# A change to a kernel

A Trainium2 kernel in raw Bass. Each change is traced through the code before it is run; then its result is given, and at the end why.

## The inputs

From the reference program:

~~~python
D_MODEL = 1024
BATCH = 1
SEQ = 128
DEPTH = 2
DEC_BATCH = 1
DEC_SEQ = 512
PAST_LEN = 128
GRID_W = 64
N_HEADS = 16
N_KV_HEADS = 4
HEAD_DIM = D_MODEL // N_HEADS
AXIS_DIM = HEAD_DIM // 2
ROPE_THETA = 10000.0
Q_BLOCK = 128
N_ATTN_LAYERS = (DEPTH + 1) // 2
N_CONV_LAYERS = DEPTH // 2
CONV_W = 3
PEER_HEADS = 8
N_KEYS = 128
N_EXPERTS = N_KEYS * N_KEYS
D_KEY = 256
D_KEY_HALF = D_KEY // 2
PEER_TOPK = 16
TOK_BLOCK = 128
N_MOD = 6
EPS = 1e-6
kernel_name = "hybrid_dit_gqa_shortconv_peer_step"
_drawn_inputs = setup_inputs
def setup_inputs(seed: int = 0) -> dict:
    key = jax.random.key(seed)
    ks = jax.random.split(key, 24)
    f32 = jnp.float32
    D = D_MODEL
    nrm = lambda k, shape, s: jax.random.normal(k, shape, f32) * s
    qkv_cols = (N_HEADS + 2 * N_KV_HEADS) * HEAD_DIM
    return {
        "x_prompt": nrm(ks[0], (BATCH, SEQ, D), 1.0),
        "x_sample": nrm(ks[1], (DEC_BATCH, DEC_SEQ, D), 1.0),
        "cache_k": nrm(ks[2], (DEC_BATCH, N_ATTN_LAYERS, PAST_LEN, N_KV_HEADS, HEAD_DIM), 1.0),
        "cache_v": nrm(ks[3], (DEC_BATCH, N_ATTN_LAYERS, PAST_LEN, N_KV_HEADS, HEAD_DIM), 1.0),
        "c": nrm(ks[4], (DEC_BATCH, D), 1.0),
        "c_ctx": nrm(ks[5], (D,), 1.0),
        "w_ada": nrm(ks[6], (DEPTH, D, N_MOD * D), 0.5 * D ** -0.5),
        "b_ada": nrm(ks[7], (DEPTH, N_MOD * D), 0.02),
        "norm_mix": 1.0 + nrm(ks[8], (DEPTH, D), 0.02),
        "norm_ffn": 1.0 + nrm(ks[9], (DEPTH, D), 0.02),
        "norm_final": 1.0 + nrm(ks[10], (D,), 0.02),
        "w_qkv": nrm(ks[11], (N_ATTN_LAYERS, D, qkv_cols), D ** -0.5),
        "q_gain": 1.0 + nrm(ks[12], (N_ATTN_LAYERS, HEAD_DIM), 0.02),
        "k_gain": 1.0 + nrm(ks[13], (N_ATTN_LAYERS, HEAD_DIM), 0.02),
        "w_o": nrm(ks[14], (N_ATTN_LAYERS, N_HEADS * HEAD_DIM, D), (N_HEADS * HEAD_DIM) ** -0.5),
        "w_bcx": nrm(ks[15], (N_CONV_LAYERS, D, 3 * D), D ** -0.5),
        "conv_w": nrm(ks[16], (N_CONV_LAYERS, CONV_W, D), CONV_W ** -0.5),
        "conv_b": nrm(ks[17], (N_CONV_LAYERS, D), 0.02),
        "w_conv_out": nrm(ks[18], (N_CONV_LAYERS, D, D), D ** -0.5),
        "w_pq": nrm(ks[19], (DEPTH, D, PEER_HEADS * D_KEY), D ** -0.5),
        "sub_keys": nrm(ks[20], (DEPTH, PEER_HEADS, 2, N_KEYS, D_KEY_HALF), D_KEY_HALF ** -0.5),
        "u_exp": nrm(ks[21], (DEPTH, N_EXPERTS, D), D ** -0.5),
        "v_exp": nrm(ks[22], (DEPTH, N_EXPERTS, D), PEER_HEADS ** -0.5),
    }
def setup_inputs(seed=0):
    import zlib
    import numpy as np
    out = dict(_drawn_inputs(seed))
    spreads = {}
    factors = {'cache_k': 5.233,
     'cache_v': 4.45,
     'norm_mix': 2.99,
     'norm_ffn': 4.348,
     'norm_final': 8.329,
     'q_gain': 8.0,
     'k_gain': 2.833,
     'conv_b': 27.588}
    for name, (base, spread) in spreads.items():
        noise = np.random.default_rng([zlib.crc32(name.encode()), seed]).standard_normal(out[name].shape)
        drawn = base * np.exp(spread * noise) if base else spread * noise
        out[name] = __import__('jax').numpy.asarray(drawn.astype(out[name].dtype))
    for name, factor in factors.items():
        out[name] = (out[name] * factor).astype(out[name].dtype)
    return out
~~~

## The kernel

This version passes the check below. Parts that the changes do not touch are left out, as marked.

~~~python
import math
import numpy as np
import concourse.bass as bass
from concourse import mybir
P = 128
ALU = mybir.AluOpType
ACT = mybir.ActivationFunctionType
F32 = mybir.dt.float32
F32R = mybir.dt.float32r
U32 = mybir.dt.uint32
AX_X = mybir.AxisListType.X
D = 1024
DJ = D // P
NS = 512
NP = 128
NT = NS + NP
# ... lines 17 to 20 left out
PH, NKEY, TOPK = 8, 128, 16
# ... lines 22 to 41 left out
_raw = _split = _proj = 0
for _name, _n in STREAM:
    RAW_AT[_name], SPLIT_AT[_name], PROJ_AT[_name] = _raw, _split, _proj
    _raw += _n
    _split += 0 if _name.startswith("ada") else _n
    _proj += 0 if _name.startswith(("ada", "dense")) else _n
RING = 6
PAIRS = DEPTH * N_ADA // 2
PAIR_0 = N_FIRST // 2
QKV_PAIR = {k: (PAIR_0 + k - 2,) for k in range(2, N_QKV)}
WO_PAIR = {k: (PAIR_0 + 10 + 2 * k, PAIR_0 + 11 + 2 * k) for k in range(7)}
BCX_PAIR = {k: (PAIR_0 + 24 + k - 2,) for k in range(2, 18)}
PAIR_BANK = (7, 6)
SLOT_TILE = (0, TT - 1, 1, 2, 3)
ROUTE_STEPS = 26
ROUTE_SPAN = ((0, 1), (11, 28), (28, 45), (45, 68), (68, 91))
EXP_AT = {9: 0, 25: 1, 42: 2, 65: 3, 88: 4}
PICKS_AT = {12: 0, 46: 1, 69: 2, 92: 3}
def _spread(a, b, k):
    return [a + (b - a) * i // k for i in range(k)]
def tile_of(g):
    return (NG + 4 * g) // P
def token_of(g):
    return (NG + 4 * g) % P
QUAD_BLOCK = _spread(13, 45, (P - NG) // 4) + _spread(47, 70, 32) + _spread(70, 93, 32) + _spread(93, 119, 32)
QUADS_AT = [[g for g in range(NQ) if QUAD_BLOCK[g] == n] for n in range(NB_E)]
# ... lines 68 to 73 stand in the diff
                u_exp, v_exp, u_blocks, v_blocks, g_dram, ge_dram, x_dram, yT, k_new, v_new):
    off = [16512]
    def sb(name, shape, dt, at=None):
        size = int(np.prod(shape[1:])) * 4
        if at is None:
            at = off[0]
            off[0] += size
        return nc.alloc_sbuf_tensor_at(name, shape, dt, offset=at), at
    X, at_X = sb("X", [P, DJ, NT], F32)
    H, at_H = sb("H", [P, DJ, NT], F32)
    HH, at_HH = sb("HH", [P, DJ, NT], F32R)
    HL, _ = sb("HL", [P, DJ, NT], F32R)
    BIG, at_BIG = sb("BIG", [P, HC, NT], F32)
    RW, _ = sb("RW", [P, RAW, DJ, P], F32)
    SH, _ = sb("SH", [P, 2, DJ, P], F32R)
    SL, _ = sb("SL", [P, 2, DJ, P], F32R)
    SK, at_SK = sb("SK", [P, HC, NKEY], F32)
    CO, _ = sb("CO", [P, C_ALL], F32)
    CAND, at_CAND = sb("CAND", [P, PH, TOPK, TOPK], F32)
    WK, at_WK = sb("WK", [P, HC, NKEY], F32)
    HTOK, at_HTOK = sb("HTOK", [P, D], F32)
    ACC, _ = sb("ACC", [P, D], F32)
    small, _ = sb("small", [P, 768], F32)
    at_small = [off[0] - 3072]
    def tiny(name, n, dt=F32, shape=None):
        t, _ = sb(name, shape or [P, n], dt, at=at_small[0])
        at_small[0] += 32 * -(-n // 8)
        return t
    CS = tiny("CS", 16, shape=[P, DJ, 2])
    M = tiny("M", 192, shape=[P, DEPTH, N_ADA, 2])
    GS = tiny("GS", 64, shape=[P, DEPTH, 2, DJ, 2])
    BA = tiny("BA", 96, shape=[P, DEPTH, N_ADA])
    GN = tiny("GN", 40, shape=[P, 5, DJ])
    HG = tiny("HG", 10)
    CV = tiny("CV", 32, shape=[P, DJ, 4])
    EP = tiny("EP", 1)
    MX = tiny("MX", 2)
    NB = tiny("NB", 2)
    RS = tiny("RS", 2)
# ... lines 113 to 116 left out
    V16, _ = sb("V16", [P, HC, TOPK], F32)
    I16, _ = sb("I16", [P, HC, TOPK], U32)
    TS, _ = sb("TS", [P, PH, TOPK], F32)
    PO, _ = sb("PO", [P, PH, TOPK], U32)
    AB, _ = sb("AB", [P, 2, PICKS], U32)
    ABF, _ = sb("ABF", [P, 2, PICKS], F32)
    I12, _ = sb("I12", [P, 2, PICKS], F32)
    EI, _ = sb("EI", [P, NPICK], U32)
    G, _ = sb("G", [P, PH, TOPK], F32)
    AA, _ = sb("AA", [P, NPICK], F32)
    WW, _ = sb("WW", [P, NPICK], F32)
    MR, _ = sb("MR", [P, 2, 2 * P], F32)
    CS4, _ = sb("CS4", [P, DJ, 32], F32)
    AW = [sb(f"AW{k}", [P, 2, DJ, P], F32, at=at)[0] for k, at in enumerate((at_HTOK, at_SK))]
    QB, _ = sb("QB", [P, 2, NT], F32, at=at_CAND)
    SC, _ = sb("SC", [P, TT, HC, NKEY], F32, at=at_BIG)
    ROWS = [sb(f"ROWS{k}", [P, D], F32, at=at_BIG + k * D * 4 if k < 4 else at_SK + (k - 4) * D * 4)[0]
            for k in range(RING)]
    GT, _ = sb("GT", [P, 2, NKEY, TG], F32, at=at_X)
    OH, _ = sb("OH", [P, 2, 2, 4, P], F32, at=at_H)
    PK, _ = sb("PK", [P, 2, 3, P], F32, at=at_H + 8192)
    GE, _ = sb("GE", [P, 4, NS], F32, at=at_H + 8192 + 3072)
    EQ, _ = sb("EQ", [P, PICKS, TOPK], F32, at=at_WK)
    GB = [sb(f"GB{k}", [P, NTG, GROUP, TG], F32, at=at)[0] for k, at in enumerate((at_BIG + 16384, at_HH))]
    GL, _ = sb("GL", [P, 4, NS], F32, at=at_BIG + 32768)
    WH, _ = sb("WH", [P, 4, NS], F32R, at=at_CAND)
    WL, _ = sb("WL", [P, 4, NS], F32R, at=at_WK)
    SQ, _ = sb("SQ", [P, 2, NT], F32, at=at_H)
    RN, _ = sb("RN", [P, 2, NT], F32, at=at_H + 2 * NT * 4)
    TR, _ = sb("TR", [P, 2, NS], F32, at=at_H + 4 * NT * 4)
    PR = [sb(f"PR{k}", [P, 2, NT], F32, at=at_H + at * NT * 4)[0] for k, at in enumerate((1, 5))]
    PT, _ = sb("PT", [P, 2, NT], F32, at=at_H + 3 * NT * 4)
    KC, _ = sb("KC", [P, 2, P], F32, at=at_CAND)
    VC, _ = sb("VC", [P, 2 * P], F32, at=at_CAND + 1024)
    SQR, _ = sb("SQR", [P, 3, NT], F32, at=at_WK)
    HH2, _ = sb("HH2", [P, DJ, NT], F32R, at=at_BIG + DJ * NT * 4)
    HL2, _ = sb("HL2", [P, DJ, NT], F32R, at=at_H)
# ... lines 154 to 160 stand in the diff
        return PSf[:, par * 1024:par * 1024 + NT]
    def at_var(n):
        return 2048 if n % 2 else 0
    def ps_halves(par):
        return PS[:, 2 * par:2 * par + 2, 0:NT // 2]
    def halves(ap):
        return ap.rearrange("p (b n) -> p b n", b=2)
    PIECES = ((NS, NT, 0), (0, NT // 2, 1), (NT // 2, NS, 1))
# ... lines 169 to 174 stand in the diff
    SEL = CO[:, C_SEL:C_SEL + 2]
    FOLD = CO[:, C_SEL:C_SEL + NG]
    COS, SIN = CO[:, C_COS:C_COS + NS], CO[:, C_SIN:C_SIN + NS]
    sem = nc.alloc_semaphore
    x_in, small_in, const_in, cache_in = sem("x_in"), sem("small_in"), sem("const_in"), sem("cache_in")
    sk_in = sem("sk_in")
    raw_in = [sem(f"raw_in{k}") for k in range(RAW)]
    raw_used = sem("raw_used")
    hi_done = sem("hi_done")
    proj_done = sem("proj_done")
    evac_done = sem("evac_done")
    eps_done, cs_done, mod_done = sem("eps_done"), sem("cs_done"), sem("mod_done")
# ... lines 187 to 192 stand in the diff
        sem(n) for n in ("hsq_done", "hvar_done", "hrt_done", "hq_done", "hrot_done", "hrope_done"))
    score_done, nb_done, exp_done, p_done, pt_done, ptc_done, pv_done, o_done = (
        sem(n) for n in ("score_done", "nb_done", "exp_done", "p_done", "pt_done",
                         "ptc_done", "pv_done", "o_done"))
    oh_done = sem("oh_done")
    act_lo, conv_hi, conv_lo = sem("act_lo"), sem("conv_hi"), sem("conv_lo")
    vt_ps, vt_done = sem("vt_ps"), sem("vt_done")
    sc_ps, sc_done = sem("sc_ps"), sem("sc_done")
    x_saved, x_back = sem("x_saved"), sem("x_back")
    ht_ps = sem("ht_ps")
    sm_in, sm_out = sem("sm_in"), sem("sm_out")
    ei_done = sem("ei_done")
    few_in, rows_free = sem("few_in"), sem("rows_free")
    few_copied, few_ps, few_done = sem("few_copied"), sem("few_ps"), sem("few_done")
    fold_ready, folded = sem("fold_ready"), sem("folded")
    row_in = [sem(f"row_in{k}") for k in range(RING)]
    rows_asked = sem("rows_asked")
    row_used = sem("row_used")
    a_done, g_done, acc_done, yt_done, peer_done = (
        sem(n) for n in ("a_done", "g_done", "acc_done", "yt_done", "peer_done"))
    y_done, out_done = sem("y_done"), sem("out_done")
    pick_ready, pick_ps, pick_done = sem("pick_ready"), sem("pick_ps"), sem("pick_done")
    oh_eq, oh_ready = sem("oh_eq"), sem("oh_ready")
    gq_done = sem("gq_done")
    gt_done = sem("gt_done")
    gw_done = [sem(f"gw_done{k}") for k in range(2)]
# ... lines 219 to 236 left out
    def squares_of(n, j):
        return SQR[:, j % 3] if n else H[:, j]
# ... lines 239 to 241 left out
    def _(sp):
        sp.dma_start(CS[:], cond).then_inc(small_in, 16)
        sp.dma_start(BA[:], bada).then_inc(small_in, 16)
        sp.dma_start(GN[:], gains).then_inc(small_in, 16)
# ... lines 246 to 262 left out
        sp.dma_start(CO[:, 0:C_COS], consts[:, 0:C_COS]).then_inc(const_in, 16)
        sp.dma_start(X[:], xT).then_inc(x_in, 16)
        for c in range(RAW, N_FIRST):
            chunk(c)
        def save_x(l):
            sp.wait_ge(xn_done, (2 * l + 2) * DJ)
            sp.dma_start(x_dram, X[:]).then_inc(x_saved, 16)
        def experts(l):
# ... lines 271 to 311 left out
            for n in range(NB_E):
# ... lines 313 to 320 left out
                if n == NB_E - 16:
                    sp.dma_start(X[:], x_dram).then_inc(x_back, 16)
        for k in range(N_QKV):
            chunk(RAW_AT["qkv"] + k)
            if k == 3:
                sp.dma_start(CO[:, C_COS:], consts[:, C_COS:]).then_inc(axes_in, 16)
# ... lines 327 to 401 left out
    def _(pe):
        mm = nc.tensor.matmul
        def modulation(name, first=0, end=N_ADA):
            g0, n0 = RAW_AT[name] // RAW, 0
            def rows(i, h):
# ... lines 407 to 409 left out
                for j in range(DJ):
                    g = j % 4
                    last = mm(PSf[32 * g:32 * g + 32, 2560 + h * 1024:2816 + h * 1024].rearrange(
                        "p (k n) -> p k n", k=2), CS4[:, j], RW[:, 2 * h:2 * h + 2, j], start=(j < 4), stop=(j >= 4))
                last.then_inc(raw_used, 2)
            def turn(i, h):
                pe.wait_ge(row_copied, i * 2 + (n0 + h + 3))
                for k in range(2):
                    last = mm(PSf[:, bass.ds(i * (2 * RAW) + (6 * 512 + 4 * h + 2 * k), 2)],
                              MR[:, h, k * P:(k + 1) * P], SEL, start=True, stop=True)
                last.then_inc(row_turned, 1)
            i0, i1 = first // RAW, end // RAW
# ... lines 422 to 424 left out
            with pe.Fori(i0 + 1, i1) as i:
                rows(i, 0)
                turn(i - 1, 1)
                rows(i, 1)
                turn(i, 0)
            turn(i1 - 1, 1)
        def pair_rows(i, place=0):
            n, at = i - PAIR_0, PAIR_BANK[place] * 512
            pe.wait_ge(aw_in[n % 2], 16 * (n // 2 + 1))
            pe.wait_ge(row_copied, 2 + i - 1)
            for j in range(DJ):
                g = j % 4
                last = mm(PSf[32 * g:32 * g + 32, at:at + 256].rearrange("p (k n) -> p k n", k=2),
                          CS4[:, j], AW[n % 2][:, :, j], start=(j < 4), stop=(j >= 4))
            last.then_inc(aw_used, 1)
        def pair_turn(i, first):
            pe.wait_ge(row_copied, 2 + i + 1)
            for k in range(2):
                at = 3840 + 4 * (i - first) + 2 * k
                last = mm(PSf[:, at:at + 2], MR[:, i % 2, k * P:(k + 1) * P], SEL, start=True, stop=True)
            last.then_inc(row_turned, 1)
        def pairs_at(table, k):
            first = min(p for t in table.values() for p in t)
            for i in table.get(k - 1, ()):
                pair_turn(i, first)
            for place, i in enumerate(table.get(k, ())):
# ... lines 451 to 466 stand in the diff
                    st, sp_ = (j == 0 and n == 0), (j == DJ - 1 and n == 2)
                    for b in range(2):
                        last = mm(PS[:, 2 * (k % 2) + b, 0:NT // 2], w[:, k % 2, j],
                                  a[:, j, b * (NT // 2):(b + 1) * (NT // 2)], start=st, stop=sp_)
            return last
        def first_products(name, ready, base, hi=HH, lo=HL):
            for k in range(2):
                wait_chunk(PROJ_AT[name], RAW_AT[name], k)
            for j in range(DJ):
                pe.wait_ge(ready, base + j + 1)
                for k in range(2):
                    for n, (w, a) in enumerate(((SH, hi), (SH, lo), (SL, hi))):
                        st, sp_ = (j == 0 and n == 0), (j == DJ - 1 and n == 2)
                        for b in range(2):
                            last = mm(PS[:, 2 * k + b, 0:NT // 2], w[:, k, j],
                                      a[:, j, b * (NT // 2):(b + 1) * (NT // 2)], start=st, stop=sp_)
                    if j == DJ - 1:
                        last.then_inc(proj_done, 1)
        def wait_chunk(s, raw, k):
            pe.wait_ge(raw_used, raw + k + 1)
            pe.wait_ge(evac_done, s + k + 1)
        def project(name, first, n, hi=HH, lo=HL, norm=None, pairs={}):
            for k in range(first, n):
                if pairs:
                    pairs_at(pairs, k)
                wait_chunk(PROJ_AT[name], RAW_AT[name], k)
                chunk_product(k, hi, lo).then_inc(proj_done, 1)
                if norm is not None and k >= 2:
                    variance(norm, k - 2)
# ... lines 496 to 501 stand in the diff
        pe.wait_ge(const_in, 16)
        pe.wait_ge(cs_done, 1)
# ... lines 504 to 509 stand in the diff
            pe.wait_ge(hsq_done, c + 1)
            if c > 0:
                pe.wait_ge(hrt_done, c)
            for b in range(2):
                last = mm(PS[:, 4 + b, 0:NT // 2], HEADM, SQ[:, c % 2, b * (NT // 2):(b + 1) * (NT // 2)],
                          start=True, stop=True)
            last.then_inc(hvar_done, 1)
        def swap_axes(c):
            pe.wait_ge(hq_done, c + 1)
            if c > 0:
                pe.wait_ge(hrope_done, c)
            mm(PS[:, 6], SWAP, BIG[:, c, 0:NS], start=True, stop=True).then_inc(hrot_done, 1)
        def turn_values(m):
            pe.wait_ge(evac_done, 2 + 10 + m + 1)
            for t in range(TT):
                last = nc.tensor.transpose(PSf[:, m * 1024 + t * P:m * 1024 + (t + 1) * P],
                                           BIG[:, 12 + m, t * P:(t + 1) * P], ID)
            last.then_inc(vt_ps, 1)
        for k in range(1, N_QKV):
            if k > 1:
                pairs_at(QKV_PAIR, k)
                wait_chunk(PROJ_AT["qkv"], RAW_AT["qkv"], k)
                chunk_product(k).then_inc(proj_done, 1)
            if k < 11:
                head_mean(k - 1)
            if k >= 2:
# ... lines 536 to 541 left out
        def scores(n):
# ... lines 543 to 546 left out
            for at, key in keys:
                for half in range(2):
                    a, b = half * HD, (half + 1) * HD
                    o = half * 1024 + at
                    last = mm(PSf[:, o:o + key.shape[-1]], BIG[a:b, c, qt * P:(qt + 1) * P], key[a:b],
# ... lines 552 to 554 left out
        def turn(n, half):
# ... lines 556 to 558 left out
            for kt in range(key_tiles(n)):
                at = 2048 + half * 512 + kt * P if kt < 4 else 3072 + half * P
                last = nc.tensor.transpose(PSf[:, at:at + P], PR[n % 2][:, half, kt * P:(kt + 1) * P], ID)
            last.then_inc(pt_done, 1)
        def values(n):
# ... lines 564 to 568 left out
            for kt in range(k):
                for half in range(2):
# ... lines 571 to 577 left out
                    last = mm(PSf[a:b, 3584:3584 + P], val, PT[:, half, kt * P:(kt + 1) * P],
# ... lines 579 to 592 left out
        project("wo", 0, N_WO, norm=1, pairs=WO_PAIR)
        def project_scores(l, name):
            pe.wait_ge(sk_in, 16 * (l + 1))
            pe.wait_ge(mod_done, 3 + l)
            def scores_of(k):
# ... lines 598 to 600 left out
                for slot, t in enumerate(SLOT_TILE):
                    at = 2048 + par * 1024 + slot * P
                    last = mm(PSf[:, at:at + P], QB[:, par, t * P:(t + 1) * P], SK[:, k], start=True, stop=True)
# ... lines 604 to 611 left out
        def experts(l, name):
            project_scores(l, name)
            for j in range(DJ):
                last = nc.tensor.transpose(PSf[:, 1024 + j * P:1024 + (j + 1) * P], H[:, j, NS:NT], ID)
            pe.wait_ge(sc_done, 2 + l * HC + N_PQ - 1)
            last = mm(IOTA_PS, ID, IOTA, start=True, stop=True)
# ... lines 618 to 620 left out
            for j in range(DJ):
                last = mm(PSf[:, 3072 + j * P:3072 + (j + 1) * P], ACC[:, j * P:(j + 1) * P], ID, start=True, stop=True)
            last.then_inc(few_ps, 1)
            r0 = RAW_AT[f"dense{l}"]
            def picks(t):
# ... lines 626 to 628 left out
                for q, src in enumerate((I12[:, 0], I12[:, 1], G[:].rearrange("p h k -> p (h k)"))):
                    last = nc.tensor.transpose(PSf[:, 2560 + q * P:2560 + (q + 1) * P], src, ID)
                last.then_inc(pick_ps, 1)
            def quad(g):
# ... lines 633 to 635 left out
                for q in range(4):
                    at = 3072 + par * 512 + q * P
                    last = mm(PSf[:, at:at + P], OH[:, par, 0, q], OH[:, par, 1, q], start=True, stop=True)
                last.then_inc(gq_done, 1)
            def u_product(n):
                pe.wait_ge(raw_used, r0 + n + 1)
                pe.wait_ge(gelu_done, l * NB_E + n + 1)
                for j in range(DJ):
                    for q, (w, a) in enumerate(((SH, HH), (SH, HL), (SL, HH))):
                        last = mm(PS[:, n % 2, NG:NS], w[:, n % 2, j], a[:, j, NG:NS],
                                  start=(j == 0 and q == 0), stop=(j == DJ - 1 and q == 2))
                last.then_inc(a_prod, 1)
            def v_products(i):
                for k in range(4):
                    pe.wait_ge(raw_used, i * 4 + (r0 + NB_E + k + 1))
                    pe.wait_ge(wl_done, i * 4 + (l * NB_E + k + 1))
                    for dj in range(DJ):
                        for m, (w, a) in enumerate(((SH, WH), (SH, WL), (SL, WH))):
                            start = isinstance(i, int) and i == 0 and k == 0 and m == 0
                            stop = isinstance(i, int) and i > 0 and k == 3 and m == 2
                            last = mm(PS[:, dj, NG:NS], w[:, k % 2, dj], a[:, k, NG:NS], start=start, stop=stop)
                    last.then_inc(v_prod, 1)
            for n in range(NB_E):
                if n in PICKS_AT:
                    picks(PICKS_AT[n])
                u_product(n)
                for g in QUADS_AT[n]:
                    if g == 0:
                        pe.wait_ge(few_done, l + 1)
                    quad(g)
            pe.wait_ge(gelu_done, 2 + (l + 1) * NB_E)
            pe.wait_ge(gt_done, 2 + (l + 1) * NQ)
            pe.wait_ge(pick_done, 4 * (l + 1))
            v_products(0)
            with pe.Fori(1, NB_E // 4 - 1) as i:
                v_products(i)
            v_products(NB_E // 4 - 1)
            pe.wait_ge(fold_ready, l + 1)
            for dj in range(DJ):
                last = mm(PS[:, dj, 0:NG], HTOK[:, dj * P:(dj + 1) * P], FOLD, start=True, stop=True)
            last.then_inc(folded, 1)
            pe.wait_ge(acc_done, l + 1)
            pe.wait_ge(v_acc, l * DJ + 4)
            for j in range(DJ):
                last = nc.tensor.transpose(PSf[:, 1024 + j * P:1024 + (j + 1) * P], ACC[:, j * P:(j + 1) * P], ID)
            last.then_inc(yt_done, 1)
# ... lines 682 to 687 stand in the diff
        first_products("co", conv_lo, 0, HH2, HL2)
        project("co", 2, N_CO, HH2, HL2, norm=3)
        experts(1, "pq1")
    @block.scalar
    def _(act):
        def split_high(name, g, k, s):
            act.wait_ge(raw_in[k], g * 16 + 16)
            act.wait_ge(proj_done, s + 1)
            nc.scalar.copy(SH[:, k % 2], RW[:, k]).then_inc(hi_done, 1)
        def split_chunk(name, k):
            split_high(name, RAW_AT[name] // RAW + k // RAW, k % RAW, PROJ_AT[name] + k)
        def pairs_out(table, k):
            for place, i in enumerate(table.get(k, ())):
                at = PAIR_BANK[place] * 512
                act.wait_ge(aw_used, i - PAIR_0 + 1)
                act.wait_ge(row_turned, 2 + i - 1)
                nc.scalar.copy(MR[:, i % 2], PSf[:, at:at + 256]).then_inc(row_copied, 1)
        def square(n, j):
            if j > 2:
                act.wait_ge(var_done, NORM_STEPS[n] + j - 2)
            if n in (1, 3):
                act.wait_ge(evac_done, 2 + PROJ_AT["wo" if n == 1 else "co"] + j + 1)
            else:
                act.wait_ge(v_acc, (n // 2 - 1) * DJ + j + 1)
            w = NS if n in (2, 4) else NT
            nc.scalar.square(squares_of(n, j)[:, 0:w], X[:, j, 0:w]).then_inc(sq_done, 1)
        def square_prompt(n):
            act.wait_ge(peer_done, n // 2)
            nc.scalar.square(H[:, :, NS:NT], X[:, :, NS:NT]).then_inc(sq_done, 1)
        def load_root():
# ... lines 718 to 724 stand in the diff
                if k >= 1 and name == "wo":
                    pairs_out(WO_PAIR, k - 1)
                if k >= 2:
                    square(norm, k - 2)
            load_root()
            split_chunk(following, 0)
            square(norm, DJ - 2)
            split_chunk(following, 1)
            square(norm, DJ - 1)
            root(norm)
        def norm(n):
            if n < 4:
                act.wait_ge(mod_done, n + 1)
            for j in range(DJ):
                act.wait_ge(xn_done, n * DJ + j + 1)
                f = n % 2
                for s, (a, b) in enumerate(((NS, NT), (0, NS))):
                    nc.scalar.activation(H[:, j, a:b], H[:, j, a:b], ACT.Identity,
                                         scale=GS[:, n // 2, f, j, s:s + 1],
                                         bias=M[:, n // 2, 3 * f * DJ + j, s:s + 1])
                act.drain()
                nc.scalar.copy(HH[:, j], H[:, j]).then_inc(h_done, 1)
        def copy_rows(name, first=0, end=N_ADA):
            n0 = 0
            with act.Fori(first // RAW, end // RAW) as i:
                for h in range(2):
                    act.wait_ge(raw_used, i * RAW + (RAW_AT[name] + 2 * h + 2))
                    act.wait_ge(row_turned, i * 2 + (n0 + h + 1))
                    nc.scalar.copy(MR[:, h], PSf[:, 2560 + h * 1024:2816 + h * 1024]).then_inc(row_copied, 1)
# ... lines 754 to 762 left out
        norm(0)
# ... lines 764 to 771 left out
        def head_roots(c):
# ... lines 773 to 775 left out
            nc.scalar.activation(halves(RN[:, c % 2]), ps_halves(2), ACT.Sqrt, bias=EP[:]).then_inc(hrt_done, 1)
# ... lines 777 to 789 left out
        def out_high(n):
            c, qt = UNITS[n]
            act.wait_ge(pv_done, n + 1)
            nc.scalar.copy(HH[:, c, qt * P:(qt + 1) * P], PSf[:, 3584:3584 + P]).then_inc(o_done, 1)
        def turned(n):
            w = key_tiles(n) * P
            for half in range(2):
                act.wait_ge(pt_done, 2 * n + half + 1)
                nc.scalar.copy(PT[:, half, 0:min(w, NS)],
                               PSf[:, 2048 + half * 512:2048 + half * 512 + min(w, NS)]).then_inc(ptc_done, 1)
            if w > NS:
                nc.scalar.copy(PT[:, :, NS:NT], PSf[:, 3072:3072 + 2 * P].rearrange("p (h k) -> p h k", h=2)
                               ).then_inc(ptc_done, 1)
        for n in range(len(UNITS)):
            w = key_tiles(n) * P
            for half in range(2):
# ... lines 806 to 808 left out
                nc.scalar.activation(PR[n % 2][:, half, 0:w], PSf[:, half * 1024:half * 1024 + w], ACT.Exp,
                                     bias=NB[:, half:half + 1], accum_out=RS[:, half:half + 1]).then_inc(exp_done, 1)
# ... lines 811 to 818 left out
        def experts(l, name):
            norm(2 * l + 1)
            act.drain()
            nc.scalar.copy(ACC[:].rearrange("p (j g t) -> p j g t", g=GQ, t=NG),
                           H[:, :, 0:NG].unsqueeze(2).to_broadcast([P, DJ, GQ, NG])).then_inc(few_copied, 1)
            def scores_out(k):
                act.wait_ge(sc_ps, l * HC + k + 1)
                at = 2048 + (k % 2) * 1024
                nc.scalar.copy(SC[:, :, k], PSf[:, at:at + NT].rearrange("p (s n) -> p s n", n=NKEY)).then_inc(sc_done, 1)
# ... lines 828 to 848 left out
            def layout(g):
# ... lines 850 to 857 left out
                nc.scalar.copy(out, PSf[:, at:at + 512].rearrange("p (t i) -> p t i", t=4)).then_inc(gt_done, 1)
# ... lines 859 to 867 left out
            def picks_out(t):
                act.wait_ge(pick_ps, l * 4 + t + 1)
                nc.scalar.copy(PK[:, t % 2].rearrange("p q t -> p (q t)"), PSf[:, 2560:2560 + 3 * P]).then_inc(pick_done, 1)
# ... lines 871 to 885 left out
            nc.scalar.copy(HTOK[:], PSf[:, 3072:4096]).then_inc(few_done, 1)
# ... lines 887 to 918 left out
        norm(2)
# ... lines 920 to 926 left out
                conv_high(q // 3 - 1)
        split_chunk("co", 0)
        split_chunk("co", 1)
        conv_high(DJ - 1)
        residual("co", 3, "pq1")
        experts(1, "pq1")
        load_root()
        for j in range(DJ):
            square(4, j)
        square_prompt(4)
        root(4)
        for j in range(DJ):
            act.wait_ge(y_done, j + 1)
            act.dma_start(yT[:, j], H[:, j]).then_inc(out_done, 16)
        act.wait_ge(out_done, 32 + 16 * DJ)
    @block.vector
    def _(dve):
        v = nc.vector
        def modulation(pair, *parts):
            dve.wait_ge(row_turned, 2 + pair + 1)
            for l, c0, c1, at in parts:
                v.tensor_tensor(M[:, l, c0:c1], PSf[:, at:at + 2 * (c1 - c0)].rearrange("p (c s) -> p c s", s=2),
                                BA[:, l, c0:c1].unsqueeze(2).to_broadcast([P, c1 - c0, 2]), ALU.add)
            dve.drain()
        def gains_of(l, f):
            return v.scalar_tensor_tensor(GS[:, l, f], M[:, l, (3 * f + 1) * DJ:(3 * f + 2) * DJ], 1.0,
# ... lines 953 to 968 stand in the diff
                scaled(j)
            if n == 0:
                modulation(PAIR_0 - 1, (0, 0, N_FIRST, 3072))
                gains_of(0, 0).then_inc(mod_done, 1)
            for j in range(DJ):
                if j + first < DJ:
                    scaled(j + first)
                low(j)
        def queries_out(l, name):
            for k in range(N_PQ):
                dve.wait_ge(proj_done, PROJ_AT[name] + k + 3)
                if k > 1:
                    dve.wait_ge(sc_ps, l * HC + k - 1)
                v.tensor_copy(halves(QB[:, k % 2]), ps_halves(k % 2)).then_inc(evac_done, 1)
        def gate_scalar(i, k, l, s):
            return M[:, l].rearrange("p c s -> p (c s)")[:, bass.ds(i * (2 * RAW) + (2 * 2 * DJ + 2 * k + s), 1)]
        def residual_out(name, n):
            with dve.Fori(0, n // RAW) as i:
                for k in range(RAW):
                    dve.wait_ge(proj_done, i * RAW + (PROJ_AT[name] + k + 3))
                    for a, b, s in PIECES:
                        x = X[:, bass.ds(i * RAW + k, 1), a:b].rearrange("p o n -> p (o n)")
                        h = a // (NT // 2)
                        last = v.scalar_tensor_tensor(x, PS[:, 2 * (k % 2) + h, a - h * (NT // 2):b - h * (NT // 2)],
                                                      gate_scalar(i, k, int(name == "co"), s), x, ALU.mult, ALU.add)
                    last.then_inc(evac_done, 1)
        def top16(vals, idx, src, wk, n, at_once):
# ... lines 996 to 999 left out
            dve.drain()
# ... lines 1001 to 1005 left out
            dve.drain()
# ... lines 1007 to 1010 left out
            dve.drain()
# ... lines 1012 to 1015 left out
            dve.drain()
        def route_halves(n):
# ... lines 1018 to 1022 left out
            v.tensor_tensor(CAND[:], vv[:, :, 0].unsqueeze(3).to_broadcast([P, PH, TOPK, TOPK]),
                            vv[:, :, 1].unsqueeze(2).to_broadcast([P, PH, TOPK, TOPK]), ALU.add)
            dve.drain()
            yield
        def route(n, picks_before):
# ... lines 1028 to 1037 left out
            v.tensor_tensor(G[:], TS[:], TS[:, :, 0:1].to_broadcast([P, PH, TOPK]), ALU.subtract).then_inc(sm_in, 1)
            dve.drain()
            v.tensor_copy(ABF[:], AB[:])
            dve.drain()
            yield
            fi = IF.rearrange("p (h c) k -> p h c k", c=2)
            for c in range(2):
                v.tensor_tensor(EQ[:], ABF[:, c].unsqueeze(2).to_broadcast([P, PICKS, TOPK]),
                                J16.unsqueeze(1).to_broadcast([P, PICKS, TOPK]), ALU.is_equal)
                dve.drain()
                yield
                e4 = EQ[:].rearrange("p (h k) j -> p h k j", k=TOPK)
                v.tensor_tensor(e4, e4, fi[:, :, c].unsqueeze(2).to_broadcast([P, PH, TOPK, TOPK]), ALU.mult)
                dve.drain()
                yield
                v.tensor_reduce(I12[:, c], EQ[:], AX_X, ALU.add)
                dve.drain()
                yield
            if n % TT < 2:
                last = v.scalar_tensor_tensor(EI[:, 0:PICKS], I12[:, 0], float(NKEY), I12[:, 1], ALU.mult, ALU.add)
# ... lines 1058 to 1061 left out
            dve.drain()
            v.reciprocal(Z[:], Z[:])
            dve.drain()
            v.tensor_tensor(G[:], G[:], Z[:].unsqueeze(2).to_broadcast([P, PH, TOPK]), ALU.mult)
        def experts(l):
            def one_hots(g):
# ... lines 1068 to 1071 left out
                v.tensor_tensor(OH[:, par], IOTA_PS.unsqueeze(1).unsqueeze(1).to_broadcast(shape),
                                pk[:, 0:2, t:t + 4].unsqueeze(3).to_broadcast(shape), ALU.is_equal).then_inc(oh_eq, 1)
            def wait_row(n):
                dve.wait_ge(row_in[n % RING], 16 * (n // RING + 1))
            def u_pick(s):
# ... lines 1077 to 1080 left out
                v.tensor_tensor_reduce(ROWS[n % RING][:], ROWS[n % RING][:], HTOK[:] if s < PG else HTOK_PS,
                                       1.0, 0.0, ALU.mult, ALU.add, AA[:, c:c + 1]).then_inc(row_used, 1)
            def v_pick(s):
                n, c, acc = (l * 2 + 1) * NPICK + s, (s + PICKS) % NPICK, HTOK if s < PG else ACC
                wait_row(n)
                v.scalar_tensor_tensor(acc[:], ROWS[n % RING][:], AA[:, c:c + 1], acc[:],
                                       ALU.mult, ALU.add).then_inc(row_used, 1)
            def route_slot(slot):
# ... lines 1089 to 1092 left out
                dve.drain()
                if slot == 1:
                    v.tensor_copy(WW[:, 0:PICKS], G[:].rearrange("p h k -> p (h k)"))
                    dve.drain()
                else:
                    dve.drain().then_inc(pick_ready, 1)
# ... lines 1099 to 1113 left out
            dve.drain().then_inc(a_done, 1)
            def weight(n):
# ... lines 1116 to 1119 left out
                v.tensor_tensor(w, w, GB[gb % 2][:, :, n % GROUP], ALU.mult).then_inc(w_done, 1)
# ... lines 1121 to 1130 left out
            for n in range(NB_E):
                if n + 2 < NB_E:
                    weight(n + 2)
                if n == 1:
# ... lines 1135 to 1137 left out
                    v.tensor_tensor(AA[:], AA[:], WW[:], ALU.mult)
                for s in range(NPICK):
                    if VPICK_AT[s] == n:
                        dve.drain()
                        v_pick(s)
                        if s == PG - 1:
                            dve.drain().then_inc(fold_ready, 1)
                if n + 2 < NB_E:
                    weight_low(n + 2)
            dve.drain().then_inc(acc_done, 1)
            dve.wait_ge(folded, l + 1)
            dve.wait_ge(x_back, 16 * (l + 1))
            for dj in range(DJ):
                x = X[:, dj, 0:NS]
                v.scalar_tensor_tensor(x, PS[:, dj], M[:, l, 5 * DJ + dj, 1:2], x, ALU.mult, ALU.add).then_inc(v_acc, 1)
            dve.wait_ge(yt_done, l + 1)
            for j in range(DJ):
                x = X[:, j, NS:NT]
                last = v.scalar_tensor_tensor(x, PSf[:, 1024 + j * P:1024 + (j + 1) * P],
                                              M[:, l, 5 * DJ + j, 0:1], x, ALU.mult, ALU.add)
# ... lines 1158 to 1164 left out
        dve.drain()
        v.memset(EP[:], EPS).then_inc(eps_done, 1)
        dve.wait_ge(small_in, 16 * 5)
        v.tensor_scalar(HG[:, 0:8], HG[:, 0:8], HD ** -0.5, None, ALU.mult)
        dve.wait_ge(x_in, 16)
        for j in range(DJ):
            v.tensor_tensor(H[:, j], X[:, j], X[:, j], ALU.mult).then_inc(sq_done, 1)
        norm(0)
        def head_rope(c):
            dve.wait_ge(hrot_done, c + 1)
            v.tensor_tensor(TR[:, c % 2], PS[:, 6], SIN, ALU.mult)
            v.tensor_tensor(BIG[:, c, 0:NS], BIG[:, c, 0:NS], COS, ALU.mult)
            dve.drain()
            v.tensor_tensor(BIG[:, c, 0:NS], BIG[:, c, 0:NS], TR[:, c % 2], ALU.add).then_inc(hrope_done, 1)
        def head_scale(c):
            dve.wait_ge(hrt_done, c + 1)
            v.reciprocal(RN[:, c % 2], RN[:, c % 2])
            dve.drain()
            v.scalar_tensor_tensor(BIG[:, c], BIG[:, c], HG[:, c:c + 1], RN[:, c % 2],
                                   ALU.mult, ALU.mult).then_inc(hq_done, 1)
        for k in range(N_QKV):
            dve.wait_ge(proj_done, PROJ_AT["qkv"] + k + 3)
            to = k if k < 10 else k + 2
            v.tensor_copy(halves(BIG[:, to]), ps_halves(k % 2)).then_inc(evac_done, 1)
# ... lines 1189 to 1195 left out
        dve.drain().then_inc(mod_done, 1)
# ... lines 1197 to 1199 left out
        def out_low(n):
# ... lines 1201 to 1203 left out
            v.tensor_tensor(HL[:, c, at], PSf[:, 3584:3584 + P], HH[:, c, at].bitcast(F32),
                            ALU.subtract).then_inc(oh_done, 1)
        for n in range(len(UNITS)):
            w = key_tiles(n) * P
            for half in range(2):
                dve.wait_ge(score_done, 2 * n + half + 1)
                v.reduce_max(MX[:, half:half + 1], PSf[:, half * 1024:half * 1024 + w], AX_X)
                dve.drain()
                v.tensor_scalar(NB[:, half:half + 1], MX[:, half:half + 1], -1.0, None, ALU.mult).then_inc(nb_done, 1)
            for half in range(2):
                dve.wait_ge(exp_done, 2 * n + half + 1)
                v.reciprocal(RI[:, half:half + 1], RS[:, half:half + 1])
                dve.drain()
                pr = PR[n % 2][:, half, 0:w]
                v.tensor_scalar(pr, pr, RI[:, half:half + 1], None,
                                ALU.mult).then_inc(p_done, 1)
# ... lines 1220 to 1223 left out
        dve.drain().then_inc(act_lo, 1)
# ... lines 1225 to 1228 left out
        norm(1)
# ... lines 1230 to 1232 left out
        norm(2)
# ... lines 1234 to 1236 left out
        for q in range(N_BCX):
            j, part = q // 3, q % 3
            dve.wait_ge(proj_done, PROJ_AT["bcx"] + q + 3)
            ps = ps_halves(q % 2)
            if part == 0:
                v.tensor_copy(halves(GC[:]), ps).then_inc(evac_done, 1)
                dve.drain()
            elif part == 1:
                v.tensor_tensor(halves(UU[:]), halves(GC[:]), ps, ALU.mult).then_inc(evac_done, 1)
                dve.drain()
                v.tensor_scalar(CC[:], UU[:], CV[:, j, 1:2], CV[:, j, 3:4], ALU.mult, ALU.add)
                dve.drain()
                for a, b in ((0, NS), (NS, NT)):
                    v.scalar_tensor_tensor(CC[:, a + 1:b], UU[:, a:b - 1], CV[:, j, 0:1], CC[:, a + 1:b], ALU.mult, ALU.add)
                dve.drain()
                for a, b in ((0, NS), (NS, NT)):
                    v.scalar_tensor_tensor(CC[:, a:b - 1], UU[:, a + 1:b], CV[:, j, 2:3], CC[:, a:b - 1], ALU.mult, ALU.add)
                dve.drain()
                if j > 0:
                    conv_low(j - 1)
            else:
                v.tensor_tensor(halves(BIG[:, j]), halves(CC[:]), ps, ALU.mult).then_inc(evac_done, 1)
                dve.drain()
        conv_low(DJ - 1)
        modulation(PAIRS - 1, (1, 16, 48, 3840))
        gains_of(1, 1).then_inc(mod_done, 1)
        residual_out("co", N_CO)
        norm(3)
        queries_out(1, "pq1")
        experts(1)
        norm(4)
    block_cm.__exit__(None, None, None)
def _constants():
    c = np.zeros((P, C_ALL), np.float32)
    p = np.arange(P)
    c[:, C_MEAN:C_MEAN + P] = 1.0 / D
    c[:, C_HEAD:C_HEAD + P] = (p[:, None] // HD == p[None, :] // HD) / np.float32(HD)
    c[:, C_SWAP:C_SWAP + P] = p[:, None] == (p[None, :] ^ 16)
    c[:, C_ID:C_ID + P] = np.eye(P)
    c[:, C_IOTA:C_IOTA + NKEY] = np.arange(NKEY)
    for s in range(32):
        c[:, C_SEL + s] = p % 32 == s
    axis = HD // 2
    inv = (np.float32(10000.0) ** (-np.arange(0, axis, 2, dtype=np.float32) / np.float32(axis))).astype(np.float32)
    t = np.arange(NS)
    place = np.where((p % HD < axis)[:, None], (t // GRID_W)[None, :], (t % GRID_W)[None, :]).astype(np.float32)
    ang = (place * inv[p % 16][:, None]).astype(np.float32)
    c[:, C_COS:C_COS + NS] = np.cos(ang)
    c[:, C_SIN:C_SIN + NS] = np.sin(ang) * np.where(p % 32 < 16, -1.0, 1.0)[:, None]
    return c
def kernel(x_prompt, x_sample, cache_k, cache_v, c, c_ctx, w_ada, b_ada, norm_mix, norm_ffn, norm_final,
           w_qkv, q_gain, k_gain, w_o, w_bcx, conv_w, conv_b, w_conv_out, w_pq, sub_keys, u_exp, v_exp):
    import concourse.bacc as _bacc
    from concourse.bass_utils import run_bass_kernel_spmd as _run
    def cols(w):
        return np.ascontiguousarray(w.reshape(DJ, P, -1, P).transpose(2, 1, 0, 3))
    a = {k: np.asarray(v) for k, v in locals().items() if isinstance(v, (np.ndarray,)) or hasattr(v, "__array__")}
    heads = [(j // 4) * 8 + half * 4 + j % 4 for j in range(8) for half in range(2)]
    wqkv = a["w_qkv"][0]
    wq = wqkv[:, :HEADS * HD].reshape(D, HEADS, HD)[:, heads].reshape(D, D)
    wo = a["w_o"][0].reshape(HEADS, HD, D)[heads].reshape(D, D)
    bcx = cols(a["w_bcx"][0]).reshape(3, DJ, P, DJ, P)
    bcx = bcx[[1, 2, 0]].transpose(1, 0, 2, 3, 4).reshape(N_BCX, P, DJ, P)
    ada = np.concatenate([cols(a["w_ada"][0]), cols(a["w_ada"][1])])
    stream = np.concatenate([
        ada[:N_FIRST], cols(wq), cols(wqkv[:, HEADS * HD:]), cols(wo), cols(a["w_pq"][0]),
        bcx, cols(a["w_conv_out"][0]), cols(a["w_pq"][1])])
    x = np.concatenate([a["x_sample"][0], a["x_prompt"][0]])
    by_chunk = lambda m: np.ascontiguousarray(m.reshape(m.shape[:-1] + (DJ, P)))
    ins = {
        "xT": np.ascontiguousarray(x.reshape(NT, DJ, P).transpose(2, 1, 0)),
        "cond": np.ascontiguousarray(np.stack([a["c_ctx"], a["c"][0]]).reshape(2, DJ, P).transpose(2, 1, 0)),
# ... lines 1309 to 1324 left out
    outs = {"yT": (P, DJ, NT), "k_new": (P, 2, NP), "v_new": (P, 2, NP)}
# ... lines 1326 to 1335 left out
    y = r["yT"].transpose(2, 1, 0).reshape(NT, D)
    k = r["k_new"].transpose(2, 1, 0).reshape(1, 1, NP, KVH, HD)
    v = r["v_new"].reshape(1, 1, NP, KVH, HD)
    return (np.ascontiguousarray(y[NS:])[None], np.ascontiguousarray(y[:NS])[None],
            np.ascontiguousarray(k), np.ascontiguousarray(v))
~~~

## The check

Each version is built for the chip and then run in the instruction-level simulator with its race detector on. The run must end, and the outputs must be finite and agree with the reference within bounds. A version can fail by a data race, a semaphore race, a deadlock, NaN or inf, wrong values, a read of memory that it has not written, or a refusal by the build. The simulator fills memory that was never written with NaN and refuses most reads of bytes that still belong to an earlier tile.

## Change 1, to the kernel above

~~~diff
--- before.py
+++ after.py
@@ -68,6 +68,7 @@
 PICK_AT = (_spread(20, 28, 9) + _spread(28, 45, 21) + _spread(45, 68, 36) + _spread(68, 91, 36)
            + _spread(91, 127, NPICK - 102))
 VPICK_AT = _spread(2, NB_E, NPICK)
+SPREAD = D / 32.0
 C_MEAN, C_HEAD, C_SWAP, C_ID, C_IOTA, C_SEL, C_COS, C_SIN = 0, 128, 256, 384, 512, 640, 672, 1184
 C_ALL = 1696
 def hybrid_step(nc, xT, cond, consts, wstream, wpairs, bada, gains, hgain, convp, kcache, vcache, subk,
@@ -154,7 +155,7 @@
     GC, _ = sb("GC", [P, NT], F32, at=at_WK)
     UU, _ = sb("UU", [P, NT], F32, at=at_WK + 2560)
     CC, _ = sb("CC", [P, NT], F32, at=at_CAND)
-    RR, _ = sb("RR", [P, NT], F32, at=at_CAND + 2560)
+    SV, _ = sb("SV", [P, NT // 4], F32, at=at_CAND + 2560)
     PS = nc.alloc_psum_tensor("PS", [P, 8, 512], F32)
     PSf = PS[:].rearrange("p b n -> p (b n)")
     def ps_pair(par):
@@ -169,6 +170,8 @@
     MEAN, HEADM, SWAP, ID = (CO[:, c:c + P] for c in (C_MEAN, C_HEAD, C_SWAP, C_ID))
     IOTA = CO[:, C_IOTA:C_IOTA + NKEY]
     HTOK_PS = PSf[:, 1024:2048]
+    def rr_ps(n):
+        return ps_halves(2 if n else 1)
     IOTA_PS = PSf[:, 2048:2048 + NKEY]
     J16 = IOTA_PS[:, 0:TOPK]
     IF = PSf[:, 2176:2176 + HC * TOPK].rearrange("p (i k) -> p i k", k=TOPK)
@@ -187,6 +190,7 @@
     row_copied, row_turned = sem("row_copied"), sem("row_turned")
     axes_in = sem("axes_in")
     aw_in, aw_used = [sem(f"aw_in{k}") for k in range(2)], sem("aw_used")
+    ri_done, rr_done = sem("ri_done"), sem("rr_done")
     sq_done, var_done, rt_done, xn_done = sem("sq_done"), sem("var_done"), sem("rt_done"), sem("xn_done")
     h_done, hl_done = sem("h_done"), sem("hl_done")
     hsq_done, hvar_done, hrt_done, hq_done, hrot_done, hrope_done = (
@@ -451,16 +455,25 @@
                 pair_rows(i, place)
         def variance(n, j):
             pe.wait_ge(sq_done, NORM_STEPS[n] + j + 1)
-            at, sq = at_var(n), squares_of(n, j)
-            last = mm(PSf[:, at:at + NS], MEAN, sq[:, 0:NS], start=(j == 0), stop=(j == DJ - 1))
-            if n not in (2, 4):
-                last = mm(PSf[:, at + NS:at + NT], MEAN, sq[:, NS:NT], start=(j == 0), stop=(j == DJ - 1))
+            at, sq, w = at_var(n), squares_of(n, j), NT // 4
+            for g in range(4):
+                end = min((g + 1) * w, NS if n in (2, 4) else NT)
+                last = mm(PSf[32 * g:32 * g + 32, at:at + end - g * w], MEAN[:, 0:32], sq[:, g * w:end],
+                          start=(j == 0), stop=(j == DJ - 1))
             last.then_inc(var_done, 1)
         def variance_prompt(n):
             pe.wait_ge(sq_done, NORM_STEPS[n + 1])
+            w = NT // 4
             for j in range(DJ):
-                last = mm(PSf[:, NS:NT], MEAN, H[:, j, NS:NT], start=(j == 0), stop=(j == DJ - 1))
+                last = mm(PSf[96:128, w - NP:w], MEAN[:, 0:32], H[:, j, NS:NT], start=(j == 0), stop=(j == DJ - 1))
             last.then_inc(var_done, 1)
+        def spread_roots(n):
+            pe.wait_ge(ri_done, n + 1)
+            w, out = NT // 4, rr_ps(n)
+            for g in range(4):
+                last = mm(out[:, g // 2, (g % 2) * w:(g % 2 + 1) * w], MEAN[32 * g:32 * g + 32], SV[32 * g:32 * g + 32],
+                          start=True, stop=True)
+            last.then_inc(rr_done, 1)
         def chunk_product(k, hi=HH, lo=HL):
             for j in range(DJ):
                 for n, (w, a) in enumerate(((SH, hi), (SH, lo), (SL, hi))):
@@ -496,6 +509,7 @@
             if norm is not None:
                 variance(norm, DJ - 2)
                 variance(norm, DJ - 1)
+                spread_roots(norm)
         pe.sem_inc(proj_done, 2)
         pe.sem_inc(gq_done, 2)
         pe.sem_inc(row_turned, 2)
@@ -504,6 +518,7 @@
         modulation("ada", 0, 8)
         for j in range(DJ):
             variance(0, j)
+        spread_roots(0)
         modulation("ada", 8, N_FIRST)
         first_products("qkv", hl_done, 0)
         def head_mean(c):
@@ -682,6 +697,7 @@
             for j in range(DJ):
                 variance(2 * l + 2, j)
             variance_prompt(2 * l + 2)
+            spread_roots(2 * l + 2)
         experts(0, "pq")
         first_products("bcx", hl_done, 2 * DJ)
         project("bcx", 2, N_BCX, pairs=BCX_PAIR)
@@ -718,7 +734,7 @@
             nc.scalar.activation(TW[:], EP[:], ACT.Sqrt)
         def root(n):
             act.wait_ge(var_done, NORM_STEPS[n + 1])
-            nc.scalar.activation(RR[:], PSf[:, at_var(n):at_var(n) + NT], ACT.Sqrt, bias=EP[:]).then_inc(rt_done, 1)
+            nc.scalar.activation(SV[:], PSf[:, at_var(n):at_var(n) + NT // 4], ACT.Sqrt, bias=EP[:]).then_inc(rt_done, 1)
         def residual(name, norm, following):
             for k in range(2 if name == "co" else 0, DJ):
                 split_chunk(name, k)
@@ -953,16 +969,19 @@
                                           GN[:, 2 * l + f].unsqueeze(2).to_broadcast([P, DJ, 2]), ALU.add, ALU.mult)
         def norm(n):
             dve.wait_ge(rt_done, n + 1)
-            v.reciprocal(RR[:], RR[:])
-            dve.drain()
+            v.reciprocal(SV[:], SV[:]).then_inc(ri_done, 1)
+            dve.wait_ge(rr_done, n + 1)
             def scaled(j):
-                v.tensor_tensor(H[:, j], X[:, j], RR[:], ALU.mult).then_inc(xn_done, 1)
+                v.scalar_tensor_tensor(halves(H[:, j]), rr_ps(n), SPREAD, halves(X[:, j]), ALU.mult, ALU.mult).then_inc(xn_done, 1)
             def low(j):
                 dve.wait_ge(h_done, n * DJ + j + 1)
                 v.tensor_tensor(HL[:, j], H[:, j], HH[:, j].bitcast(F32), ALU.subtract).then_inc(hl_done, 1)
             if n == 4:
+                v.tensor_scalar(GN[:, 4], GN[:, 4], SPREAD, None, ALU.mult)
+                dve.drain()
                 for j in range(DJ):
-                    v.scalar_tensor_tensor(H[:, j], X[:, j], GN[:, 4, j:j + 1], RR[:], ALU.mult, ALU.mult).then_inc(y_done, 1)
+                    v.scalar_tensor_tensor(halves(H[:, j]), rr_ps(4), GN[:, 4, j:j + 1], halves(X[:, j]),
+                                           ALU.mult, ALU.mult).then_inc(y_done, 1)
                 return
             first = DJ if n == 0 else 2
             for j in range(first):
~~~

### Trace

1. Hunks, in order.
 - `SPREAD = D / 32.0` = 32.0.
 - `RR` [P,640] becomes `SV` [P,160] at `at_CAND + 2560`.
 - `rr_ps(n)`: `ps_halves(1)` (banks 2, 3) for n = 0, otherwise `ps_halves(2)` (banks 4, 5).
 - Semaphores `ri_done`, `rr_done`.
 - `variance`: four M=32 matmuls into quadrants 32g, 160 columns at `at_var(n)`. `variance_prompt`: quadrant 3, columns 32:160.
 - `spread_roots(n)`: four K=32 matmuls from `SV`, called in `project`, after `variance(0, j)`, and after `variance_prompt`.
 - `root`: Sqrt of 160 columns into `SV`.
 - DVE `norm`: reciprocal of `SV`, handshake, `scaled` from PSUM; for n = 4, `GN[:, 4]` times 32.

2. Arithmetic. NT = 640, so w = 160. For g = 0 the output is partitions 0:32, tokens 0:160; g = 1 gives 160:320; g = 3 gives partitions 96:128, tokens 480:640. `MEAN[:, 0:32]` is 1/1024 everywhere, so each quadrant holds 32 equal rows of the mean square. `spread_roots` sums 32 rows times 1/1024, giving rr/32, and `SPREAD` restores rr. Group g lands in bank g//2 at column (g%2)·160, token 320·(g//2) + 160·(g%2) = 160g. This matches `halves(X[:, j])`. All factors are powers of two, so rounding hardly moves.

3. n = 2 and 4. `end = min((g+1)*160, 512)`: g = 3 ends at 512, so columns 0:32 take tokens 480:512. The prompt writes `PSf[96:128, 32:160]`, 128 columns for tokens 512:640. All 160 columns of all quadrants are therefore written before `root`.

4. Does the prompt's `start=(j == 0)` spoil the sample's columns 0:32 in the same bank 0 and quadrant 3? The Trainium skill's PSUM page says such a start clears the bits of the bank and quadrant, not the data. The eight sample matmuls of that quadrant have already been issued, and TensorE matmuls complete in program order; nothing accumulates there afterwards. The sums survive. For `variance` itself, each g owns its quadrant, so the four groups open at once do not clear one another.

5. In `spread_roots`, g = 0 and g = 1 share a bank, both with start and stop. The second clears bits over columns 0:160, but no later matmul adds there. Data stays.

6. Operand rules. Matmul operands `MEAN[32g:...]` and `SV[32g:...]` start on the same partition, 0/32/64/96, and outputs start at 32g or 0. No output passes a bank: at most columns 0:160 or 160:320. `scalar_tensor_tensor` has one PSUM input, `rr_ps`; X and H are SBUF, and all three are [P,2,320]. The n = 4 scalar is [P,1]. These are legal.

7. Row tiles. g = 0 and g = 1 of `spread_roots` use row groups 0 and 32 and write all quadrants of one bank with no wait between them. The PSUM page warns that different row tiles writing one bank at the same time can collide on silicon. The addresses are disjoint and the two belong to one engine's queue. Whether the check models concurrency inside the array is not shown, so this stays an open risk.

8. Banks for n = 0. Could `first_products("qkv", ...)` overwrite banks 2, 3 while DVE reads them? It waits `hl_done` ≥ 1. In `norm(0)`, `first = DJ`, so all eight `scaled` precede `low(0)`, whose completion gives that 1. DVE is strict FIFO; the reads are done. Meanwhile `modulation("ada", 8, N_FIRST)` writes columns 2560:2816 and 3584:3840 (banks 5, 7) and 3072 onward (bank 6), away from 2 and 3, which explains the separate choice.

9. Banks for n = 1 and 3. Variance sits in bank 4; `root` reads it, then `rt_done`, reciprocal, `ri_done`, and only then does PE overwrite banks 4, 5. Next on PE are products in banks 0 to 3. `scores_of` writes 2048 onward, which is bank 4 again; its waits are left out. It consumes `QB`, which DVE writes in `queries_out` after `norm`, so any wait covering `QB` covers the reads of `rr_ps`. Pairs use banks 6, 7.

10. Banks for n = 2 and 4. Variance is in bank 0, spread in 4, 5. The expert outputs in all eight banks were read by DVE before `norm(2)` in its queue, and `ri_done` = 3 comes after them. `bcx` products take banks 0 to 3. For n = 2, `first = 2`, so later `scaled` overlap products, but in different banks. `variance(3)` reaches bank 4 only after conv work that follows.

11. `SV` lifetime. ACT writes it, DVE inverts it, PE reads after `ri_done`; DVE waits `rr_done` before going on to `QB` or `CC`. The dropped drain guarded `scaled` reading `RR`; no DVE instruction behind the reciprocal in `norm` now reads `SV`. `SV` ends at CAND+3200, inside the old 5120 extent; `KC` and `VC` end at 2048.

12. Counts. `rr_done` and `ri_done` rise once per norm, in order 0, 1, 2, 3, 4: `spread_roots(0)`, `project` with norm 1, `experts(0)` with 2, `project` with 3, `experts(1)` with 4. Waits are n + 1. Each has one producer, so no race.

13. Does the new PE wait close a cycle? For n = 1, `residual` on ACT reaches `root` after splits whose `proj_done` PE has already sent. The pair turns (last at k = 7) precede `spread_roots`, so DVE modulation can finish. For n = 3 the printed order `residual_out("co", N_CO)`, `norm(3)` suffices. For n = 0, ACT lines around `root(0)` are left out. PE splits `ada` at 8 around `variance(0, j)`, and `copy_rows` takes `first` and `end`; no printed line puts the second part before `root(0)`.

14. n = 4: `GN[:, 4]` is scaled once, then drained before use as a scalar. `gains_of` uses `GN[:, 2 * l + f]`, at most 3. H is rewritten only after `rr_done`, hence after `variance_prompt` read it.

15. Weighing. No certain fault appears. The riskiest new access is DVE's read of banks 2, 3 at n = 0, closed by `first = DJ if n == 0 else 2`. Remaining doubts are the row tiles of step 7 and the unseen ACT order of step 13. The forecast is a pass, with a bank conflict the likeliest alternative.

Verdict before the run: it passes the check (chance of passing: 75 in 100).

### Result

The version failed with a data race.

~~~text
PsumBankConflict: PSUM bank conflict (core 0): PE WRITE(PS) and the earlier PE WRITE(PS) both use PSUM bank 2, partitions 0-31, and nothing orders them: the earlier instruction is PE instruction #73 and engine PE is only synchronized with PE instructions through #72. PSUM collision: two Tensor Engine matmuls from different row tiles (stationary operands at SBUF partitions 0 and 32, tiling mode 32x128) write the same PSUM bank quadrant (partitions 0-127 and 0-127) without ordering. The PE array runs different row tiles of one tiling mode concurrently; on trn2 this is NRT error 1004 (PSUM_COLLISION) at 4 or more fp32 columns per matmul and silently wrong sums at 1-2 columns.
Prior Instruction I-7397 :  PE Matmult wait:S[ri_done]>=1 out=[dt.float32@PS_set+1024:[[4096, 128], [1, 160]]] in=[dt.float32@SV_125_set:[[160, 32], [1, 160]], dt.float32@CO_58_set:[[1696, 32], [1, 128]]] start_tensor_calc=True stop_tensor_calc=True tile_size=(32, 128) tile_position=(0, 0) 
Current Instruction I-7398 :  PE Matmult out=[dt.float32@PS_set+1184:[[4096, 128], [1, 160]]] in=[dt.float32@SV_125_set+5120:[[160, 32], [1, 160]], dt.float32@CO_58_set+54272:[[1696, 32], [1, 128]]] start_tensor_calc=True stop_tensor_calc=True tile_size=(32, 128) tile_position=(32, 0) 
~~~

## Trying a fix

Step 7 found this. I-7397 and I-7398 are g = 0 and g = 1 of `spread_roots(0)`, row tiles 0 and 32, columns 1024 and 1184 of bank 2. Groups 2 and 3 repeat it in bank 3. Each write must wait for its predecessor's completion.

~~~diff
--- before.py
+++ after.py
@@ -472,7 +472,8 @@
             w, out = NT // 4, rr_ps(n)
             for g in range(4):
-                last = mm(out[:, g // 2, (g % 2) * w:(g % 2 + 1) * w], MEAN[32 * g:32 * g + 32], SV[32 * g:32 * g + 32],
-                          start=True, stop=True)
-            last.then_inc(rr_done, 1)
+                if g > 0:
+                    pe.wait_ge(rr_done, 4 * n + g)
+                mm(out[:, g // 2, (g % 2) * w:(g % 2 + 1) * w], MEAN[32 * g:32 * g + 32], SV[32 * g:32 * g + 32],
+                   start=True, stop=True).then_inc(rr_done, 1)
         def chunk_product(k, hi=HH, lo=HL):
             for j in range(DJ):
@@ -971,5 +972,5 @@
             dve.wait_ge(rt_done, n + 1)
             v.reciprocal(SV[:], SV[:]).then_inc(ri_done, 1)
-            dve.wait_ge(rr_done, n + 1)
+            dve.wait_ge(rr_done, 4 * (n + 1))
             def scaled(j):
                 v.scalar_tensor_tensor(halves(H[:, j]), rr_ps(n), SPREAD, halves(X[:, j]), ALU.mult, ALU.mult).then_inc(xn_done, 1)
~~~

Each matmul now raises `rr_done` on completion and the next waits for it, so no two row tiles run together. The count becomes 4 per norm, and DVE waits for 4(n + 1); the next norm's increments follow that wait through `ri_done`. No space changes. PE passed `ri_done` >= 1 in the failed run, so the ACT order at n = 0 is sound. A fault hidden in the later norms remains possible. Chance of passing: 86 in 100.

The patched version passed the check.

The pass confirms that the waits on `rr_done` order the row tiles in the check; a chip was not tried. The patch cures the fault: g = 1 now waits for the completion of g = 0, and g = 3 for that of g = 2. "Each write must wait for its predecessor's completion" is too wide: g = 2 starts another bank and needs no wait on g = 1. "columns 1024 and 1184 of bank 2" are offsets in `PS`; in bank 2 they are columns 0 and 160.

## Why change 1 failed

The rule stands in the Trainium skill's PSUM page: different row tiles may not write one bank × quadrant at once, and disjoint columns do not help. At 160 fp32 columns the page gives error 1004, so a run of the failing version on the chip would be expected to end with that error. Before the change, `MEAN` contracted all 128 partitions and gave its result on all of them; no row split was needed.

The trace in hindsight. Step 7 had the pair, the row groups and the rule in hand, then left them as "an open risk": "The addresses are disjoint and the two belong to one engine's queue." Neither excuses it, since the PSUM page says that a different address in the same bank × quadrant still collides, and it measures error 1004 for different row tiles at 4 or more fp32 columns. `w` = 160, and no wait inside the loop, settled the rest before the run.

Step 15's "No certain fault appears", and its choice of the n = 0 read as riskiest, are therefore wrong, though it named a bank conflict as the likeliest alternative. Step 4's "TensorE matmuls complete in program order" serves its own case, but queue order gives no protection across different row tiles of one tiling mode that write one bank × quadrant. Step 5 is right about the flags; its "Data stays" took the two writes to be ordered.

The kernel's `scores` also splits the contraction, by `BIG[a:b]`, but places the halves apart with `o = half * 1024 + at`. That contrast was printed.

To carry over. When a matmul is split along its contraction partitions, list for each row tile the PSUM bank and quadrants it writes. Two different row tiles of one tiling mode that write one bank × quadrant need the first write's completion ordered before the second, by a semaphore wait, direct or through another engine, or by an explicit drain on TensorE, whatever columns they use and although they share the TensorE queue. Row tiles that write different banks need no such wait.
